# A change to a kernel

A Trainium2 kernel in raw Bass. Each change is traced through the code before it is run; then its result is given, and at the end why.

## The inputs

From the reference program:

~~~python
D_MODEL = 1024
BATCH = 1
SEQ = 512
DEPTH = 2
DEC_BATCH = 8
DEC_SEQ = 4
PAST_LEN = 1024
PAGE_SIZE = 128
N_ATTN_LAYERS = (DEPTH + 1) // 2
N_CONV_LAYERS = DEPTH // 2
A_WIDTH = D_MODEL // 2
HD_A = 64
H_A = A_WIDTH // (2 * HD_A)
DK_A = 2 * HD_A
DV_A = 2 * HD_A
B_WIDTH = D_MODEL - A_WIDTH
CONV_B_WIDTH = 31
C_WIDTH = D_MODEL
CONV_C_WIDTH = 3
IN_EVEN = 3 * A_WIDTH + 2 * B_WIDTH
N_GROUPS = 4
EXPERTS_PER_GROUP = 8
N_EXPERTS = N_GROUPS * EXPERTS_PER_GROUP
TOP_K_IN_GROUP = 2
F_EXPERT = 512
MOE_BLOCK = 128
Q_BLOCK = 128
ALIBI_MAX = 8.0
EPS = 1e-6
NEG_BIG = -1e30
kernel_name = 'hybrid_diffattn_conformer_shortconv_hmoe_step'
~~~

The reference program's inputs, by name, type and shape:

~~~text
x_prompt: float32 [1, 512, 1024]
x_sample: float32 [8, 4, 1024]
cache_k: float32 [1, 80, 128, 4, 128]
cache_v: float32 [1, 80, 128, 4, 128]
state_conv_b: float32 [1, 8, 30, 512]
state_conv_c: float32 [1, 8, 2, 1024]
page_table: int32 [8, 8]
c_prompt: float32 [1, 1024]
c_sample: float32 [8, 1024]
norm_mix_g: float32 [2, 1024]
norm_ffn_g: float32 [2, 1024]
w_ada: float32 [2, 1024, 6144]
b_ada: float32 [2, 6144]
w_in_a: float32 [1, 1024, 2560]
q_norm_g: float32 [1, 2, 64]
k_norm_g: float32 [1, 2, 64]
lam_q1: float32 [1, 64]
lam_k1: float32 [1, 64]
lam_q2: float32 [1, 64]
lam_k2: float32 [1, 64]
subln_g: float32 [1, 128]
convb_w: float32 [1, 31, 1, 512]
convb_b: float32 [1, 512]
convb_ln_g: float32 [1, 512]
convb_ln_b: float32 [1, 512]
w_out_a: float32 [1, 1024, 1024]
w_in_c: float32 [1, 1024, 3072]
convc_w: float32 [1, 3, 1, 1024]
w_out_c: float32 [1, 1024, 1024]
w_group: float32 [2, 1024, 4]
b_group: float32 [2, 4]
w_router: float32 [2, 1024, 32]
b_router: float32 [2, 32]
w_gate_up: float32 [2, 32, 1024, 1024]
w_down: float32 [2, 32, 512, 1024]
~~~

## The kernel

This version passes the check below. Parts that the changes do not touch are left out, as marked.

~~~python
from contextlib import ExitStack
import numpy as np
import concourse.bass as bass
from concourse import mybir
F32 = mybir.dt.float32
I32 = mybir.dt.int32
ALU = mybir.AluOpType
ACT = mybir.ActivationFunctionType
AX = mybir.AxisListType.X
P = 128
D = 1024
KD = D // P
TP, NSEQ, TS = 512, 8, 4
NS = NSEQ * TS
T = TP + NS
NT = TP // P + 1
LS = NT - 1
# ... lines 18 to 22 left out
E, G, EG = 32, 4, 8
FE = 512
CAP = 64
XC = 32
NB = 1 + 16
assert CAP + XC * (NB - 1) >= T
PAIRS = E // 2
XTRA = 2 * (2 * T // XC)
XR = -(-(E * CAP + (XTRA + NB - 1) * XC) // P) * P
BIG = 1e30
EPS = 1e-6
LAM_INIT = 0.2
NR = E + G
# ... lines 36 to 41 stand in the diff
    return EG * (n % G) + n // G
def constants():
    c = np.zeros((P, NC), np.float32)
    p = np.arange(P)
    turn = np.arange(E)
    c[:, C_ID:C_ID + P] = np.eye(P)
# ... lines 48 to 60 left out
def slot_numbers():
    return np.tile(np.arange(NB * CAP, dtype=np.float32), (P, 1))
# ... lines 63 to 81 left out
W_U, W_US, W_CV, W_V, W_RAW, W_SG = 0, 2168, 3256, 5432, 7992, 9528
W_N = W_SG + T
W_PT, W_E = W_RAW, W_CV
W_QB, W_S, W_KT, W_PS, W_OS, W_CM = 1216, 2240, 3296, 7992, 8568, 9592
W_RN = W_US
W_VP, W_CG, W_Y3, W_VS, W_VK, W_VN, W_ST = 0, 514, 1602, 2146, 2530, 2546, 3072
W_AP, W_BP, W_AS, W_BS = 4096, 5120, 6144, 7168
# ... lines 89 to 101 stand in the diff
            return ctx.enter_context(nc.sbuf_tensor(name, shape, dt))
        def sem(name):
# ... lines 104 to 112 stand in the diff
        wr = sb("wr", [P, 2, KD, NR])
        rb = sb("rb", [P, 2, NR])
        prm = sb("prm", [P, 289])
        qkg = sb("qkg", [P, 2, P])
        lamw = sb("lamw", [P, 8])
        cT = sb("cT", [P, KD, 32])
        st = sb("st", [P, 96])
# ... lines 120 to 124 left out
        ps = ctx.enter_context(nc.psum_tensor("ps", [P, 8, 512], F32))
        x_dram = nc.dram_tensor("x_rows", (XR, D), F32).ap()
        ident, ones, upper = C[:, C_ID:C_ID + P], C[:, C_ONE:C_ONE + P], C[:, C_UP:C_UP + P]
        epsc = C[:, C_EPS:C_EPS + 1]
        bT = prm[:, 0:96]
        gT = prm[:, 96:128].rearrange("p (n c) -> p n c", c=KD)
        cbb, lng, lnb, subg = prm[:, 128:132], prm[:, 132:136], prm[:, 136:140], prm[:, 140:141]
# ... lines 132 to 139 stand in the diff
            return v.rearrange(f"p ({' '.join(n)}) -> p {' '.join(n)}", **dict(zip(n, dims)))
        def bank(b, *dims, rows=P, at=0):
            v = ps[0:rows, b, at:at + int(np.prod(dims))]
            if len(dims) == 1:
                return v
            n = "abcd"[:len(dims)]
            return v.rearrange(f"p ({' '.join(n)}) -> p {' '.join(n)}", **dict(zip(n, dims)))
        uT, uS = w(W_U, 4, PAD + TP), w(W_US, 4, NSEQ, PAD + TS)
        cv, V, raw, sg = w(W_CV, 4, T), w(W_V, NT, 512), w(W_RAW, 3, 512), w(W_SG, T)
        hflat = Hb[:, :, :].rearrange("p a b -> p (a b)")
        QT = hflat[:, 0:H * T].rearrange("p (h t) -> p h t", h=H)
        KT = hflat[:, H * T:2 * H * T].rearrange("p (h t) -> p h t", h=H)
# ... lines 152 to 161 stand in the diff
            at = 2 * i + k
            r = P if i < LS else NS
            if i < 2:
                return hflat[0:r, D * at:D * at + D]
            if i < LS:
                return W[0:r, D * (at - 4):D * (at - 4) + D]
            return tflat[0:r, D * (1 + k):D * (2 + k)]
        def store_rows(eng, at, y, done_sem, parts=2):
            r, n = P // parts, D // parts
            for z in range(parts):
                eng.dma_start(x_dram[at, n * z:n * z + n], y[r * z:r * z + r, :]).then_inc(done_sem, 16)
        SMP_U, SMP_QKV, SMP_WO, SMP_IN = 0, 2, (5, 13), 7
        smp_rows = (W[0:P, W_RB:W_RB + 512], W[0:P, W_RB + 512:W_RB + 1024], sq)
        smp_rows_wo = (W[0:P, W_GS + D:W_GS + D + 512], W[0:P, 3072:3584])
        smp_done = [W[0:P, at:at + 4 * 3 * NS].rearrange("p (q s t) -> p q s t", q=4, s=3) for at in (W_RB + 1024, W_RB)]
        def rows(i):
            return P if i < LS else NS
        def toks(i):
# ... lines 180 to 186 stand in the diff
            "params_in x_in page_in c_tr c_ev smp_mm smp_ok ada_mm row_ok row_tr prm_tr lam_sum lam_exp ada_ev "
            "u_mm u_sig u_ok u_state st_tr st_ev conv un_ok uo_tr uo_ev "
            "tok_mm tok_copy tok_sq tok_ss tok_root tok_n tok_g tok_tr tok_ev kv_out "
            "bias_in at_s at_b at_m at_e at_p at_tr at_pt at_o at_ov "
            "sp_q sp_kt sp_eva sp_evd sp_s sp_new sp_d sp_exp sp_pt sp_ptev sp_ov sp_oev sp_ot sp_h "
            "on_sq on_mm on_root on_ok ln_mm ln_x ln_sq ln_root ln_n out_dma "
            "bch_mm cg_ok z_ok vs_in vs_tr vs_ok vo_tr vo_ok dve carried rows_set pad_set c_in misc_in route_in").split()}
# ... lines 194 to 206 stand in the diff
        steps = [(c, k) for c in range(4) for k in range(BW + 1)]
        WITH_U, WITH_QK = 18, 8
        def conv_done(c, k):
# ... lines 210 to 222 stand in the diff
            def link(ins):
                n[0] += 1
                ins.then_inc(S[name], 1)
                eng.wait_ge(S[name], n[0])
            return link
        def meet(eng, k):
            eng.drain().then_inc(phase_end, 1)
            eng.wait_ge(phase_end, 4 * (k + 1))
        def done(l, n):
            return n + (E * l + AHEAD + 1)
        def pdone(l, p):
            return p + (PAIRS * l + AHEAD + 1)
        def further(eng, l, e, one_pass, ways=(4, 4)):
            passes = eng.value_load(tab[l][0:1, 0, bass.ds(e, 1)], min_val=1, max_val=NB)
            def some(ways, first, before):
                with eng.Fori(0, ways[0]) as i:
# ... lines 239 to 244 left out
                    eng.nop()
            with eng.If(passes > 1):
                before = eng.value_load(tab[l][0:1, 1, bass.ds(e, 1)], min_val=0, max_val=XTRA - 1)
# ... lines 248 to 262 stand in the diff
        @block.sync
        def _(sp):
            def load(s, src):
                sp.dma_start(ring[:, s, :].rearrange("p (k n) -> p k n", k=KD), src).then_inc(slot_in[s], 16)
# ... lines 267 to 273 left out
            for s, col in enumerate((3, 4, 0, 1, 2)):
                if s >= 2:
                    sp.wait_ge(S["ada_mm"], s - 1)
                load(s, wina[:, :, 512 * col:512 * col + 512])
            sp.wait_ge(S["ada_mm"], ADA0)
            ada_load(ADA0)
            wouta = a["w_out_a"][0].rearrange("(k p) n -> p k n", p=P)
            for l in range(2):
                for dst, src in ((rb[:, l, 0:G], a["b_group"][l:l + 1, :].to_broadcast([P, G])),
# ... lines 283 to 285 left out
                    sp.dma_start(dst, src).then_inc(S["route_in"], 16)
            sp.wait_ge(S["page_in"], 16)
            ck = a["cache_k"][0].rearrange("n r h d -> n r (h d)")
            cvd = a["cache_v"][0].rearrange("n r h d -> n r (h d)")
            def cache(s, n, src):
                for g in range(NPG):
                    page = sp.value_load(pgt[0:1, n * NPG + g:n * NPG + g + 1], min_val=0, max_val=a["cache_k"].shape[1] - 1)
                    sp.dma_start(ring[:, s, 512 * g:512 * g + 512], src[page, :, :]).then_inc(slot_in[s], 16)
            sp.wait_ge(S["u_mm"], 4)
            cache(0, 0, ck)
            cache(1, 1, ck)
            for n in range(ADA0 + 1, ADA):
                if n < ADA0 + 4:
                    sp.wait_ge(S["tok_mm"], NT * (n - ADA0))
                else:
                    sp.wait_ge(S["ada_mm"], n - 3)
                ada_load(n)
            sp.wait_ge(S["ada_mm"], ADA - 3)
            load(5, wouta[:, :, 0:512])
            sp.wait_ge(S["ada_mm"], ADA)
            load(4, wouta[:, :, 512:1024])
            for n in range(2, NSEQ):
                sp.wait_ge(S["sp_kt"], 8 * (n - 1))
                cache(n % 2, n, ck)
            for n in (6, 7):
                sp.wait_ge(S["sp_kt"], 8 * (n + 1))
                cache(n % 2, n, cvd)
            def experts(l):
                gu = a["w_gate_up"][l].rearrange("e (k p) n -> e p k n", p=P)
# ... lines 315 to 321 stand in the diff
                        sp.wait_ge(S["sp_ov"], (6, 7, 5, 8)[s])
                    elif l == 0:
                        layer_wait(sp, 0, "wo_mm", NT if s == 5 else 2 * NT)
                    elif s < 2:
                        layer_wait(sp, 1, "wo_mm", NT * (s + 1))
# ... lines 327 to 357 stand in the diff
                    yield k
            experts(0)
            winc = a["w_in_c"][0].rearrange("(k p) n -> p k n", p=P)
            for j in range(2):
                if j:
                    for i in range(NT):
                        sp.wait_ge(y_in[i], 32)
# ... lines 365 to 368 left out
            sp.wait_ge(S["bch_mm"], 4)
# ... lines 370 to 373 left out
        def _(pe):
            mm, tr = nc.tensor.matmul, nc.tensor.transpose
# ... lines 376 to 387 left out
            def ada_product(n, b):
                pe.wait_ge(slot_in[ada_slot(n)], ada_in(n))
# ... lines 390 to 399 left out
            for n in range(ADA0):
# ... lines 401 to 403 left out
                if n == 0:
# ... lines 405 to 407 left out
                    tr(ps[:, 6, 165:289], W[0:124, 2 * P:3 * P], ident[0:124, 0:124]).then_inc(S["prm_tr"], 1)
# ... lines 409 to 440 left out
            def spread(l, n, src, b0, at=W_RA):
                for c in range(KD):
                    mm(ps[:, b0 + c // 4, P * (c % 4):P * (c % 4) + P], src[:, c, 0:1].to_broadcast([P, P]), ident,
                       start=True, stop=True)
                layer_wait(pe, l, "rep_ok", n)
                for c in range(KD):
                    x = mm(ps[0:NS, b0 + 2 + c // 4, P * (c % 4):P * (c % 4) + P], w(at, KD, NS)[:, c, :], ident,
                           start=True, stop=True)
                return x
# ... lines 450 to 637 left out
            def values(i):
                n = order_v[i]
                if n < 6:
                    pe.wait_ge(v_in[n % 2], seq * (n // 2) + seq)
                    s = 2 + n % 2
                else:
                    pe.wait_ge(slot_in[n % 2], 5 * seq + 16)
# ... lines 645 to 698 left out
            mm(ps[:, 4, 0:H * NS], ones, sq[:, 0:H * NS], start=True, stop=True).then_inc(S["on_mm"], 1)
# ... lines 700 to 702 left out
            spread(0, 3, mod(0, 2), 0).then_inc(L["gate_mm"], 1)
# ... lines 704 to 706 left out
            def ffn(l, k0):
                layer_wait(pe, l, "wo_mul", 2 * NT)
                def logits(i):
                    layer_wait(pe, l, "ev2a", min(2 * i + 2, 2 * LS + 1))
# ... lines 711 to 713 left out
                    if i == LS:
                        x.then_inc(L["lg_mm"], 1)
                if l == 0:
                    pe.wait_ge(S["route_in"], 128)
                for i in range(LS):
                    layer_wait(pe, l, "h_ok", i + 1)
# ... lines 720 to 727 left out
                layer_wait(pe, l, "h_ok", NT)
                for c in range(KD):
                    x = tr(ps[:, 4, NS * c:NS * c + NS], Hb[0:NS, LS, P * c:P * c + P], ident[0:NS, 0:NS])
                x.then_inc(L["tr2"], 1)
                logits(LS - 1)
                logits(LS)
                layer_wait(pe, l, "r_ok", 1)
# ... lines 735 to 745 stand in the diff
                    x.then_inc(signal, 1)
                def h_turns(src, j, signal):
# ... lines 748 to 785 stand in the diff
                        x.then_inc(F["products"], 1)
                        pe.wait_ge(F["dve"], c * 4 - 2)
                        pe.wait_ge(M["ht_ok"], done(l, n - 2))
# ... lines 789 to 825 stand in the diff
            h_spreads(1)
            layer_wait(pe, 1, "bc_ev", 8)
            for j, i in enumerate(in_turn):
                pe.wait_ge(L["xn_d"], per_layer["xn_d"] + j + 1)
                if i == LS:
                    for c in range(KD):
                        x = tr(ps[:, 7, NS * c:NS * c + NS], Hb[0:NS, LS, P * c:P * c + P], ident[0:NS, 0:NS])
# ... lines 833 to 843 left out
            for c in range(KD):
                x = tr(ps[:, 7, 16 * c:16 * c + 16], w(W_ST, D, rows=16)[:, P * c:P * c + P], ident[0:16, 0:16])
            x.then_inc(S["vs_tr"], 1)
            pe.wait_ge(S["vs_ok"], 1)
            for c in range(KD):
                if c >= 2:
                    pe.wait_ge(S["z_ok"], c - 1)
                for s in range(3):
                    r = 3 * (c // 4) + s
                    if c % 4 == 0:
                        pe.wait_ge(slot_in[r], in0[r] + 16 * PAIRS + 16)
                        if s:
                            pe.wait_ge(S["smp_ok"], SMP_IN + r)
                        sample_strips(3, hT, r)
                    ws = tile8(r)[:, :, P * (c % 4):P * (c % 4) + P]
                    for k in range(KD):
                        x = mm(ps[:, 4 * (c % 2) + s, :], ws[:, k, :], hT[:, k, 0:TP], start=(k == 0), stop=(k == KD - 1))
# ... lines 861 to 873 left out
            spread(1, 3, mod(1, 2), 4).then_inc(L["gate_mm"], 1)
# ... lines 875 to 878 left out
        def _(act):
            fn = nc.scalar.activation
            def copy(out, src, **k):
                return fn(out, src, ACT.Copy, **k)
            def ld(dst, src, name="params_in"):
                act.dma_start(dst, src).then_inc(S[name], 16)
            for n in ("xa_ok", "silu_ok", "y_ok"):
                act.sem_inc(M[n], AHEAD)
            for j in range(2):
                act.sem_inc(y_out[j], 32)
# ... lines 889 to 892 left out
            act.dma_start(X[:, 0:4, :], a["x_prompt"][0].rearrange("(i p) d -> p i d", p=P)).then_inc(S["x_in"], 16)
            act.dma_start(X[0:NS, LS, :], a["x_sample"].rearrange("s t d -> (s t) d")).then_inc(S["x_in"], 16)
# ... lines 895 to 904 left out
            fn(W[0:9, W_C:W_C + D], W[0:9, W_C:W_C + D], ACT.Silu).then_inc(S["c_ev"], 1)
            act.wait_ge(S["c_tr"], 1)
            copy(cT[:, :, 0:9], bank(7, KD, 9)).then_inc(S["c_ev"], 1)
# ... lines 908 to 913 left out
            def ada_row(n, b, at):
                act.wait_ge(S["ada_mm"], n + 1)
                copy(w(at, 512), ps[:, b, :]).then_inc(S["row_ok"], 1)
# ... lines 917 to 922 left out
            def rms(l, r):
# ... lines 924 to 927 left out
                root(st[:, 8:8 + NT], st[:, 0:NT], D).then_inc(L[f"rms{r}_root"], 1)
            def h_rows(l):
                layer_wait(act, l, "bc_mm", 1)
                for n, at in enumerate((W_AP, W_AS, W_BP, W_BS)):
                    r = NS if n % 2 else P
                    for z in range(2):
                        copy(w(at + 512 * z, 512, rows=r), ps[0:r, 2 * n + z, :]).then_inc(L["bc_ev"], 1)
            def norm(l):
# ... lines 936 to 941 left out
                for i in range(2):
                    fn(Hb[:, i, :], X[:, i, :], ACT.Copy, scale=st[:, 16 + i:17 + i]).then_inc(L["xn_a"], 1)
            def norm_ev(l):
                for c in range(0, KD, 2):
                    layer_wait(act, l, "tr1", c + 1)
                    fn(hT[:, c, 0:TP], ps[:, c % 4, :], ACT.Identity, scale=scT[:, l, c, 0:1],
                       bias=mod(l, 0)[:, c, 0:1]).then_inc(L["ev1a"], 1)
            def sample_row(n, b, to):
                act.wait_ge(S["smp_mm"], n + 1)
                copy(to, ps[:, b, :]).then_inc(S["smp_ok"], 1)
            def gates(l, name, to=w(W_G, D), to_s=w(W_GS, D, rows=NS), b=4):
                layer_wait(act, l, name + "_mm", 1)
                for z in range(2):
                    copy(to[:, 512 * z:512 * z + 512], ps[:, b + z, :]).then_inc(L[name + "_ev"], 1)
                    copy(to_s[:, 512 * z:512 * z + 512], ps[0:NS, b + 2 + z, :]).then_inc(L[name + "_ev"], 1)
# ... lines 957 to 1015 left out
            for c in range(4):
# ... lines 1017 to 1019 left out
                fn(w(W_RAW, 2, T)[:, c % 2, :], cv[:, c, :], ACT.Square).then_inc(S["ln_sq"], 1)
            act.wait_ge(S["ln_mm"], 5)
            root(sg[:, 0:TP], ps[:, 2, :], 512).then_inc(S["ln_root"], 1)
            root(sg[:, TP:T], ps[:, 3, 0:NS], 512).then_inc(S["ln_root"], 1)
# ... lines 1024 to 1049 left out
            for u in range(4 * H):
# ... lines 1051 to 1057 left out
                copy(w(W_PT, 4, TP)[:, 0:i + 1, P * i:P * i + P], bank(4 + u % 2, i + 1, P)).then_inc(S["at_pt"], 1)
                if i == 3:
# ... lines 1060 to 1062 left out
                    copy(hT[:, h, 0:TP], ps[:, 6, :]).then_inc(S["at_ov"], 1)
                    act.wait_ge(S["at_ov"], h + 1)
                    fn(sq, hT[:, h, 0:TP], ACT.Square).then_inc(S["on_sq"], 1)
# ... lines 1066 to 1072 left out
            def keys(n, qs):
                for q in qs:
# ... lines 1075 to 1077 left out
                    copy(w(W_KT, 2 * H, 512)[:, q, :], ps[:, 4, :]).then_inc(S["sp_eva"], 1)
# ... lines 1079 to 1081 left out
            def weights(g):
# ... lines 1083 to 1085 left out
                copy(w(W_PS, 64 * NPG), ps[:, 3, :]).then_inc(S["sp_ptev"], 1)
                copy(w(W_PS + 64 * NPG, 64, rows=NS), ps[0:NS, 2, 64:128]).then_inc(S["sp_ptev"], 1)
            def values(i):
# ... lines 1089 to 1091 left out
                copy(w(W_OS, 2, 512)[:, i % 2, :], ps[:, 6 + i % 2, :]).then_inc(S["sp_oev"], 1)
# ... lines 1093 to 1107 left out
            fn(sq[:, 0:H * NS].rearrange("p (h t) -> p h t", h=H), hT[:, 0:H, TP:T], ACT.Square).then_inc(S["on_sq"], 1)
            act.wait_ge(S["on_mm"], H + 1)
            root(w(W_RN, H * NS), ps[:, 4, 0:H * NS], 2 * HD).then_inc(S["on_root"], 1)
            h_rows(0)
# ... lines 1112 to 1117 stand in the diff
                    r = rows(i)
                    layer_wait(act, l, "wo_add", NT + i + 1)
                    fn(w(W_SC, D, rows=r), X[0:r, i, :], ACT.Square, accum_out=st[0:r, i:i + 1]).then_inc(L["rms2_sum"], 1)
                    layer_wait(act, l, "rms2_sum", i + 1)
                    root(st[0:r, 8 + i:9 + i], st[0:r, i:i + 1], D).then_inc(L["rms2_root"], 1)
                for i in range(LS):
                    for z in range(2):
                        layer_wait(act, l, "tr2", 2 * i + z + 1)
                        copy(hT[:, 4 * z:4 * z + 4, toks(i)], bank(2 * (i % 2) + z, 4, P)).then_inc(L["ev2a"], 1)
                layer_wait(act, l, "tr2", 2 * LS + 1)
                copy(hT[:, :, TP:T], bank(4, KD, NS)).then_inc(L["ev2a"], 1)
# ... lines 1129 to 1144 stand in the diff
                        fn(hh2, ps[:, 2 + j, 0:P], ACT.Silu).then_inc(F["act"], 1)
# ... lines 1146 to 1151 stand in the diff
                    carry(act)
                    fn(hh[:, j, :], ps[:, 2 + j, 0:256], ACT.Silu).then_inc(M["silu_ok"], 1)
                    if nxt is not None:
                        pair_turned(*nxt)
                    act.wait_ge(M["down_mm"], done(l, n))
                    act.wait_ge(y_out[j], p * 32 + (32 * PAIRS * l + 32))
                    carry(act)
                    copy(yh[:, j, :], ps[:, 5 + j, :]).then_inc(M["y_ok"], 1)
# ... lines 1160 to 1167 stand in the diff
                ya = y_pair(i, 0)
                fn(ya, ya, ACT.Copy, scale=wts[0:rows(i), 0, i:i + 1]).then_inc(L["y_w1"], 1)
            def norm_tile(j):
                i, r = in_turn[j], rows(in_turn[j])
                layer_wait(act, 0, "y_add", j + 1)
                fn(Hb[0:r, i, :], X[0:r, i, :], ACT.Square, accum_out=st[0:r, i:i + 1]).then_inc(L["rms1_sum"], 1)
                layer_wait(act, 1, "rms1_sum", j + 1)
                root(st[0:r, 8 + i:9 + i], st[0:r, i:i + 1], D).then_inc(L["rms1_root"], 1)
            ffn(0, 6)
            for j in range(2):
                act.wait_ge(y_out[j], 32 * PAIRS + 32)
# ... lines 1179 to 1184 left out
            act.dma_start(w(W_ST, D, rows=16), a["state_conv_c"][0].rearrange("s t c -> (s t) c")).then_inc(S["vs_in"], 16)
            for c in range(0, KD, 2):
                layer_wait(act, 1, "tr1", c + 2)
                fn(hT[:, c, 0:TP], ps[:, c, :], ACT.Identity, scale=scT[:, 1, c, 0:1],
                   bias=mod(1, 0)[:, c, 0:1]).then_inc(L["ev1a"], 1)
            for c in range(KD):
# ... lines 1191 to 1197 left out
                copy(g[:, 0:TP], ps[:, 4 * (c % 2) + 1, :]).then_inc(S["cg_ok"], 1)
                if c % 4 == 0:
                    copy(smp_done[c // 4], bank(7 if c < 4 else 3, 4, 3, NS)).then_inc(S["cg_ok"], 1)
            meet(act, 7)
            act.wait_ge(S["vo_tr"], 1)
            for z in range(2):
                copy(tflat[0:2, 512 * z:512 * z + 512], ps[0:2, z, :]).then_inc(S["vo_ok"], 1)
                copy(tflat[0:NS, D + 512 * z:D + 512 * z + 512], ps[0:NS, 2 + z, :]).then_inc(S["vo_ok"], 1)
            act.wait_ge(S["vo_ok"], 4)
            act.dma_start(o["conv_c_prompt"][0, 0], tflat[0:2, 0:D]).then_inc(S["out_dma"], 16)
            for s in range(NSEQ):
                act.dma_start(o["conv_c_sample"][0, s], tflat[TS * s + 2:TS * s + 4, D:2 * D]).then_inc(S["out_dma"], 16)
# ... lines 1210 to 1214 left out
            for j, i in enumerate(in_turn):
                layer_wait(act, 1, "y_add", j + 1)
                dst = o["y_prompt"][0, toks(i), :] if i < LS else o["y_sample"].rearrange("s t d -> (s t) d")
                act.dma_start(dst, X[0:rows(i), i, :]).then_inc(S["out_dma"], 16)
            act.wait_ge(S["out_dma"], 304 + 16 * NT)
        @block.vector
        def _(dve):
# ... lines 1222 to 1441 left out
                v.tensor_copy(w(at, KD, NSEQ, TS), b3(src[:, :, 1:9], TS)).then_inc(L["rep_ok"], 1)
# ... lines 1443 to 1458 left out
            stt(out=hT[:, 0:H, TP:T], in0=hT[:, 0:H, TP:T], scalar=subg, in1=rn, op0=ALU.mult, op1=ALU.mult).then_inc(
# ... lines 1460 to 1463 left out
            def out_mul(l):
                layer_wait(dve, l, "gate_ev", 4)
                for u in range(2 * NT):
# ... lines 1467 to 1470 left out
                    tt(w(W_YB, 2, 512, rows=rows(i))[:, u % 2, :], ps[0:rows(i), u % 4, :],
                       w((W_G if i < LS else W_GS) + 512 * z, 512, rows=rows(i)), ALU.mult).then_inc(L["wo_mul"], 1)
# ... lines 1473 to 1475 left out
            def ffn(l, k0):
# ... lines 1477 to 1492 left out
                layer_wait(dve, l, "lg_mm", 1)
# ... lines 1494 to 1518 left out
                tt(cum[:, NT, :], cum[:, NT - 1, :], cc[:, NT - 1, :], ALU.add).then_inc(L["r_ok"], 1)
                link(tt(st[:, 56:76].rearrange("p (i g) -> p i g", g=G), lg[:, :, 0:G], b3(gm, G), ALU.subtract))
                link(tt(st[:, 76:81], v2, v1, ALU.subtract))
                v.tensor_copy(st[:, 86:87], st[:, 80:81]).then_inc(L["r_dif"], 1)
                layer_wait(dve, l, "cnt_mm", 1)
# ... lines 1524 to 1539 left out
                v.tensor_copy(idx[:, :, :].rearrange("p k i -> p (k i)"), st[:, 24:24 + 2 * NT]).then_inc(L["idx_ok"], 1)
                link(ts(tab[l][:, 0, :], ex[0:1, 16:48], 1.0, None, ALU.add))
                link(tt(late[:, 0:1], late[:, 0:1], pa[:, 47:48], ALU.add))
                v.tensor_copy(tab[l][:, 1, :], bef[0:1, :]).then_inc(L["bounds"], 1)
                layer_wait(dve, l, "r_exp", 1)
                gs, w1, w2 = st[:, 81:86], wts[:, 0, :], wts[:, 1, :]
                link(v.tensor_reduce(gs, st[:, 56:76].rearrange("p (i g) -> p i g", g=G), AX, ALU.add))
                link(stt(out=w1, in0=st[:, 76:81], scalar=1.0, in1=gs, op0=ALU.add, op1=ALU.mult))
                link(v.reciprocal(w1, w1))
                link(tt(w2, w1, st[:, 76:81], ALU.mult))
# ... lines 1550 to 1561 stand in the diff
                        v.tensor_copy(flat(xT2), ps[:, 0, 0:KD * XC]).then_inc(F["dve"], 1)
                        dve.wait_ge(F["act"], c)
                        carry(dve)
                        tt(hh2, hh2, ps[:, 2 + j, P:2 * P], ALU.mult).then_inc(F["dve"], 1)
                        dve.wait_ge(F["products"], c * 4 + 3)
                        v.tensor_copy(flat(hhT2), ps[:, 4 + 3 * j, 0:P]).then_inc(F["dve"], 1)
                        dve.wait_ge(F["products"], c * 4 + 4)
                        dve.wait_ge(F["stored"], c * 64)
                        carry(dve)
                        v.tensor_copy(yh2, ps[:, 5 + j, 0:256]).then_inc(F["dve"], 1)
                    further(dve, l, n, one_pass)
                    dve.wait_ge(M["silu_ok"], done(l, n))
                    tt(hh[:, j, :], hh[:, j, :], ps[:, 2 + j, 256:512], ALU.mult).then_inc(M["h_ok"], 1)
                    if nxt is not None:
                        pair_turned(*nxt)
                    dve.wait_ge(M["ht_mm"], done(l, n))
# ... lines 1578 to 1591 stand in the diff
                layer_wait(dve, 1, "rms1_root", j + 1)
                link(v.reciprocal(st[0:r, 16 + i:17 + i], st[0:r, 8 + i:9 + i]))
                ts(Hb[0:r, i, :], X[0:r, i, :], st[0:r, 16 + i:17 + i], None, ALU.mult).then_inc(L["xn_d"], 1)
# ... lines 1595 to 1597 left out
            for j in range(NT):
# ... lines 1599 to 1601 left out
                if j == 1:
# ... lines 1603 to 1605 left out
                    tt(hs, hs, b3(mod(1, 0)[:, :, 1:9], TS), ALU.add).then_inc(L["ev1d"], 1)
# ... lines 1607 to 1616 left out
            for c in range(KD):
# ... lines 1618 to 1633 left out
                tt(zT[:, c, TP:T], y3[:, TP:T], smp_done[c // 4][:, c % 4, 0, :], ALU.mult).then_inc(S["z_ok"], 1)
# ... lines 1635 to 1641 left out
        def _(pool):
            g = nc.gpsimd
            meet(pool, 0)
            for u in range(2 * NT):
# ... lines 1646 to 1649 left out
                g.tensor_tensor(rv, rv, qkg[0:r, u // NT:u // NT + 1, :].to_broadcast([r, H, P]), ALU.mult).then_inc(
# ... lines 1651 to 1666 left out
            def cache(n):
                for k in range(NPG):
                    page = pool.value_load(pgt[0:1, n * NPG + k:n * NPG + k + 1], min_val=0,
                                           max_val=a["cache_v"].shape[1] - 1)
                    pool.dma_start(ring[:, 2 + n % 2, 512 * k:512 * k + 512], cvp[page, :, :]).then_inc(v_in[n % 2], 16)
# ... lines 1672 to 1690 left out
            def ffn(l, k0):
                layer_wait(pool, l, "h_ok", NT)
                layer_wait(pool, l, "idx_ok", 1)
                for i in range(NT):
                    for k in range(2):
                        g.indirect_dma_start(out=x_dram, out_offset=bass.IndirectOffsetOnAxis(
                            ap=idx[0:rows(i), k, i:i + 1], axis=0), in_=Hb[0:rows(i), i, :], in_offset=None,
                            bounds_check=XR - 1, oob_is_err=False).then_inc(L["disp"], 16)
# ... lines 1699 to 1705 stand in the diff
                        pool.dma_start(xg2, x_dram[bass.ds(c * XC + (E * CAP - XC), XC), :]).then_inc(F["gathered"], 16)
                    further(pool, l, n, one_pass)
                each_expert(pool, step)
                for j in range(2):
                    pool.wait_ge(y_out[j], 32 * PAIRS * (l + 1) + 32)
# ... lines 1711 to 1746 left out
~~~

## The check

Each version is built for the chip and then run in the instruction-level simulator with its race detector on. The run must end, and the outputs must be finite and agree with the reference within bounds. A version can fail by a data race, a semaphore race, a deadlock, NaN or inf, wrong values, a read of memory that it has not written, or a refusal by the build. The simulator fills memory that was never written with NaN and refuses most reads of bytes that still belong to an earlier tile. The race detector takes semaphore waits and drains, with what follows from them, as order. Queue order serves between TensorE's matmuls and transposes, except in the row-tile case below; on another engine it does not order a compute instruction's write after an earlier compute instruction's read, whatever the distance. It also counts as data races, when nothing orders them, two engines on one PSUM bank and 32-partition quadrant, reads included; two matmuls from different row tiles of one tiling mode into one bank and quadrant; and two Pool instructions in which different Q7 cores both read or both write the same 16 partitions, the cores being counted from each operand's start partition. A wait on an engine's compute instruction covers its earlier compute instructions. Most reads of SBUF or PSUM bytes last written under another tensor's name are refused, padding included.

## Change 1, to the kernel above

~~~diff
--- before.py
+++ after.py
@@ -36,6 +36,7 @@
 MODS = 6
 SLOT = 4096
 NSLOT = 6
+NRING = 9
 C_ID, C_ONE, C_UP, C_I32, C_I32M, C_GRPM, C_I32N, C_ROW, C_FAR, C_PASS, C_EPS, C_SUM, NC = (
     np.cumsum([0, P, P, P, E, E, E, NT * E, E, E, NB - 1, 1, 32]).tolist())
 def expert_of(n):
@@ -89,13 +90,18 @@
 R_LG, R_ME, R_HOT, R_CC, R_CUM, R_T, R_M2, R_PR, R_MH, R_TH, R_EX = (
     2048, 2232, 2392, 2712, 2872, 3064, 3224, 3384, 3544, 3864, 4376)
 assert R_TH + E * (NB - 1) <= R_EX
-W_XG, W_XT, W_HH, W_HT, W_Y = 0, 2048, 4096, 4608, 5120
-W_XG2, W_XT2, W_HH2, W_HT2, W_Y2, W_G2 = 6144, 7168, 7680, 7936, 8192, 8704
+M_HB, M_HT, M_W = 0, NT * D, NT * D + KD * T
+M_XG, M_XT, M_Y = M_HB, M_HB + 1024, M_HB + 4096
+M_HH, M_HHT, M_XT2, M_HH2, M_HHT2, M_Y2, M_END = M_HT, M_HT + 512, M_HT + 1024, M_HT + 1280, M_HT + 1408, M_HT + 1536, M_HT + 1792
+M_SLOT = (M_END + SLOT, M_END + 2 * SLOT, M_END)
+W_G2, T_G2S = 8704, 3072
 W_ROW = 2048
 W_AR = W_US + 512
 W_G, W_YB, W_SC, W_GS = 0, 1024, 2048, 8192
 W_RA, W_RB = 9760, 8448
-assert W_RA + KD * NS <= W_N and W_RB + KD * NS <= W_G2 and R_EX + 6 * 48 <= W_BP and W_G2 + D <= W_RA
+assert W_RA + KD * NS <= W_N and W_RB + KD * NS <= W_G2 and R_EX + 6 * 48 <= W_BP
+assert M_W + W_G2 + D <= M_SLOT[1] + SLOT <= M_W + W_RA and M_SLOT[1] <= M_W + W_G2 and M_W + R_EX + 6 * 48 <= M_SLOT[1]
+assert M_SLOT[2] <= M_HT + T_G2S and M_HT + T_G2S + D <= M_W
 def hybrid_step(nc, a, o):
     with ExitStack() as ctx:
         def sb(name, shape, dt=F32):
@@ -104,9 +110,10 @@
             return ctx.enter_context(nc.semaphore(name))
         ring = sb("ring", [P, NSLOT, SLOT])
         X = sb("X", [P, NT, D])
-        Hb = sb("Hb", [P, NT, D])
-        hT = sb("hT", [P, KD, T])
-        W = sb("W", [P, W_N])
+        M_ = sb("M", [P, M_W + W_N])
+        Hb = M_[:, M_HB:M_HT].rearrange("p (a b) -> p a b", a=NT)
+        hT = M_[:, M_HT:M_W].rearrange("p (c t) -> p c t", c=KD)
+        W = M_[:, M_W:M_W + W_N]
         C = sb("C", [P, NC])
         modT = sb("modT", [P, 2 * MODS * KD, 9])
         scT = sb("scT", [P, 4, KD, 9])
@@ -132,8 +139,8 @@
         ccw = prm[:, 141:165].rearrange("p (w c) -> p w c", c=KD)
         cbw = prm[:, 165:289].rearrange("p (w c) -> p w c", c=4)
         neglam = lamw[:, 4:5]
-        def w(at, *dims, rows=P):
-            v = W[0:rows, at:at + int(np.prod(dims))]
+        def w(at, *dims, rows=P, of=W, base=0):
+            v = of[0:rows, base + at:base + at + int(np.prod(dims))]
             if len(dims) == 1:
                 return v
             n = "abcd"[:len(dims)]
@@ -152,10 +159,14 @@
         sq = hflat[:, 2 * H * T:2 * H * T + 512]
         zT = hflat[:, 0:KD * T].rearrange("p (c t) -> p c t", c=KD)
         vS, vK, vN = w(W_VS, KD, NSEQ, 2 + TS), w(W_VK, KD, 2), w(W_VN, KD, NS)
-        xg, xT = w(W_XG, 2, D), w(W_XT, 2, KD, P)
-        hh, hhT, yh = w(W_HH, 2, 256), w(W_HT, 2, 2, P), w(W_Y, 2, 512)
-        xg2, xT2 = w(W_XG2, D, rows=XC), w(W_XT2, KD, XC)
-        hh2, hhT2, yh2 = w(W_HH2, P), w(W_HT2, 4, XC), w(W_Y2, 256)
+        def m(at, *dims):
+            return w(at - M_W, *dims, of=M_, base=M_W)
+        xg, xT = m(M_XG, D), m(M_XT, 3, KD, P)
+        hh, hhT, yh = m(M_HH, 2, 256), m(M_HHT, 2, 2, P), m(M_Y, 2, 512)
+        xg2, xT2 = X[XC:2 * XC, LS, :], m(M_XT2, KD, XC)
+        hh2, hhT2, yh2 = m(M_HH2, P), m(M_HHT2, 4, XC), m(M_Y2, 256)
+        def slot(s):
+            return ring[:, s, :] if s < NSLOT else M_[:, M_SLOT[s - NSLOT]:M_SLOT[s - NSLOT] + SLOT]
         tflat = hT[:, :, :].rearrange("p c t -> p (c t)")
         in_turn = (LS,) + tuple(range(LS))
         def y_pair(i, k):
@@ -180,7 +191,7 @@
             return slice(P * i, P * i + rows(i))
         def mod(l, m):
             return modT[:, MODS * KD * l + KD * m:MODS * KD * l + KD * m + KD, :]
-        slot_in = [sem(f"slot_in{s}") for s in range(NSLOT)]
+        slot_in = [sem(f"slot_in{s}") for s in range(NRING)]
         v_in = [sem(f"v_in{j}") for j in range(2)]
         phase_end = sem("phase_end")
         S = {n: sem(n) for n in (
@@ -194,13 +205,14 @@
         per_layer = dict(rms1_sum=NT, rms1_root=1, rms1_inv=1, rms2_sum=NT, rms2_root=NT, xn_a=2, xn_d=3, tr1=KD + 1,
                          ev1a=4, ev1d=5, gate_mm=1, gate_ev=4, wo_mm=2 * NT, wo_mul=2 * NT, wo_add=2 * NT, bc_mm=1,
                          bc_ev=8, rep_ok=4, h_ok=NT, disp=32 * NT, tr2=2 * LS + 1, ev2a=2 * LS + 1, lg_mm=1,
-                         r_dif=1, r_exp=1, r_ok=1, cnt_mm=1, idx_ok=1, bounds=1, gate2_mm=1,
+                         r_dif=1, r_exp=1, r_ok=1, cnt_mm=1, idx_ok=1, bounds=1, gate2_mm=2,
                          gate2_ev=4, y_w1=NT, y_add=NT)
         L = {n: sem(n) for n in per_layer}
         def layer_wait(eng, l, name, n):
             eng.wait_ge(L[name], per_layer[name] * l + n)
         M = {n: sem("m_" + n) for n in "xt_mm xa_ok xd_ok g0_mm gu_mm silu_ok h_ok ht_mm ht_ok down_mm y_ok".split()}
-        x_in, y_out = ([sem(f"{n}{j}") for j in range(2)] for n in ("x_rows_in", "y_rows_out"))
+        x_in = sem("x_rows_in")
+        y_out = [sem(f"y_rows_out{j}") for j in range(2)]
         y_in = [sem(f"y_pair_in{i}") for i in range(NT)]
         F = {n: sem("f_" + n) for n in "gathered products act dve stored".split()}
         AHEAD = 2
@@ -210,13 +222,14 @@
             return steps.index((c, k)) + 1
         order_v = (0, 1, 2, 3, 4, 6, 7, 5)
         seq = 16 * NPG
-        in0 = [16 + 5 * seq] * 2 + [112, 112, 128, 112]
+        in0 = [16 + 5 * seq] * 2 + [112, 112, 128, 112] + [0] * 3
         ADA, ADA0 = 4 * NSLOT, 4
         def ada_slot(n):
             return 2 + n if n < ADA0 else (5, 2, 3, 4)[n % 4]
         def ada_in(n):
             return 16 if n < ADA0 else 16 * (n // 4 + 1 + (n % 4 > 0))
-        in1 = [in0[s] + 16 * PAIRS + (32 if s < 2 else 16) for s in range(NSLOT)]
+        in_layer = [16 * len(range(s // 3, E, 3)) for s in range(NRING)]
+        in1 = [in0[s] + in_layer[s] + (32 if s < 2 else 16 if s < NSLOT else 0) for s in range(NRING)]
         base_in = [in0, in1]
         def linker(eng, name):
             n = [0]
@@ -248,15 +261,15 @@
                 some(ways, 1, before)
                 eng.nop()
             eng.nop()
-        def each_expert(eng, step):
-            def quad(q, last=False):
-                step(4 * q, 0, 2 * q, 0)
-                step(4 * q + 1, 1, 2 * q, 0, nxt=(1, q, 2 * q + 1))
-                step(4 * q + 2, 0, 2 * q + 1, 1)
-                step(4 * q + 3, 1, 2 * q + 1, 1, nxt=None if last else (0, q + 1, 2 * q + 2))
-            with eng.Fori(0, E // 4 - 1) as q:
-                quad(q)
-            quad(E // 4 - 1, last=True)
+        def each_expert(eng, step, between=lambda: None):
+            with eng.Fori(0, E // 6) as q:
+                for i in range(0, 6, 2):
+                    p = 3 * q + i // 2
+                    step(6 * q + i, 0, p, i // 2, (i % 3, 2 * q + i // 3), first=True)
+                    step(6 * q + i + 1, 1, p, i // 2, ((i + 1) % 3, 2 * q + (i + 1) // 3), nxt=((i // 2 + 1) % 3, p + 1))
+            between()
+            step(E - 2, 0, PAIRS - 1, 0, (0, E // 3))
+            step(E - 1, 1, PAIRS - 1, 0, (1, E // 3))
         def carry(eng):
             eng.sem_inc(S["carried"], 1)
         block = ctx.enter_context(nc.Block())
@@ -315,7 +328,7 @@
                 dn = a["w_down"][l].rearrange("e (k p) n -> e p k n", p=P)
                 def part(e, j, k):
                     src = gu[e, :, 4 * k:4 * k + 4, :] if k < 2 else dn[e, :, :, :]
-                    sp.dma_start(ring[:, 3 * j + k, :].rearrange("p (k n) -> p k n", k=4), src).then_inc(
+                    sp.dma_start(slot(3 * j + k).rearrange("p (k n) -> p k n", k=4), src).then_inc(
                         slot_in[3 * j + k], 16)
                 for s in range(NSLOT):
                     if l == 0 and s < 4:
@@ -327,31 +340,22 @@
                     else:
                         sp.wait_ge(S["bch_mm"], 4 * (s // 3 + 1))
                     part(EG * (s // 3), s // 3, s % 3)
-                def rows_in(p, j):
-                    sp.wait_ge(M["xt_mm"], pdone(l, p - 2))
-                    sp.dma_start(xg[:, j, :], x_dram[bass.ds(P * p, P), :]).then_inc(x_in[j], 16)
-                def step(n, j, e, pair=None):
-                    sp.wait_ge(M["g0_mm"], done(l, n))
-                    part(e, j, 0)
-                    sp.wait_ge(M["gu_mm"], done(l, n))
-                    part(e, j, 1)
-                    if pair is not None:
-                        rows_in(*pair)
-                    sp.wait_ge(M["down_mm"], done(l, n))
-                    part(e, j, 2)
-                layer_wait(sp, l, "disp", 32 * NT)
-                rows_in(0, 0)
-                rows_in(1, 1)
-                step(0, 0, 2 * EG, pair=(2, 0))
-                def quad(q, last=False):
-                    step(4 * q + 1, 1, 3 * EG + q)
-                    step(4 * q + 2, 0, q + 1, pair=(2 * q + 3, 1))
-                    step(4 * q + 3, 1, EG + q + 1)
-                    step(4 * q + 4, 0, 2 * EG + q + 1, pair=None if last else (2 * q + 4, 0))
-                with sp.Fori(0, 6) as q:
-                    quad(q)
-                quad(6, last=True)
-                step(E - 3, 1, E - 1)
+                layer_wait(sp, l, "h_ok", NT)
+                layer_wait(sp, l, "lg_mm", 1)
+                part(2 * EG, 2, 1)
+                part(2 * EG, 2, 2)
+                layer_wait(sp, l, "bounds", 1)
+                part(2 * EG, 2, 0)
+                def step(q, i):
+                    n, e = 12 * q + i, EG * ((i + 3) % G) + 3 * q + (i + 3) // G
+                    for k, name in enumerate(("g0_mm", "gu_mm", "down_mm")):
+                        sp.wait_ge(M[name], done(l, n))
+                        part(e, i % 3, k)
+                with sp.Fori(0, 2) as q:
+                    for i in range(12):
+                        step(q, i)
+                for i in range(E - 3 - 24):
+                    step(2, i)
             def slots_done(l, n):
                 for k, name in enumerate(("g0_mm", "gu_mm", "down_mm")):
                     sp.wait_ge(M[name], done(l, n))
@@ -735,11 +739,10 @@
                 mm(ps[:, 6, 0:E * NT + E], ones, w(R_CUM, E * NT + E), start=True, stop=False, skip_group_check=True)
                 mm(ps[:, 6, 0:E * NT], upper, w(R_CC, E * NT), start=False, stop=True, skip_group_check=True).then_inc(
                     L["cnt_mm"], 1)
-                spread(l, 4, mod(l, 5), 0).then_inc(L["gate2_mm"], 1)
                 meet(pe, k0)
-                def gate_up(xt, j, half, signal):
+                def gate_up(xt, j, group, half, signal):
                     for k in range(4 * half, 4 * half + 4):
-                        at = ring[:, 3 * j + half, D * (k % 4):D * (k % 4) + D].rearrange("p (g f) -> p g f", g=2)
+                        at = slot(3 * group + half)[:, D * (k % 4):D * (k % 4) + D].rearrange("p (g f) -> p g f", g=2)
                         for z in range(2):
                             x = mm(ps[CAP * z:CAP * z + CAP, 2 + j, :], xt[:, k, :], at[:, :, 256 * z:256 * z + 256],
                                    start=(k == 0), stop=(k == KD - 1))
@@ -748,38 +751,39 @@
                     for k in range(2):
                         x = tr(ps[:, 4 + 3 * j, P * k:P * k + P], src[:, P * k:P * k + P], ident)
                     x.then_inc(signal, 1)
-                def down(ht, j, signal):
+                def down(ht, j, group, signal):
                     for k in range(FE // P):
                         for z in range(2):
                             at = D * k + 512 * z
                             x = mm(ps[CAP * z:CAP * z + CAP, 5 + j, :], ht[:, k % 2, CAP * (k // 2):CAP * (k // 2) + CAP],
-                                   ring[:, 3 * j + 2, at:at + 512], start=(k == 0), stop=(k == FE // P - 1))
+                                   slot(3 * group + 2)[:, at:at + 512], start=(k == 0), stop=(k == FE // P - 1))
                     x.then_inc(signal, 1)
-                def pair_turns(lane, count, p):
-                    pe.wait_ge(x_in[lane], count * 16 + (16 * (PAIRS // 2) * l + 16))
+                def pair_turns(lane, p):
+                    pe.wait_ge(x_in, p * 16 + (16 * PAIRS * l + 16))
                     pe.wait_ge(M["xa_ok"], pdone(l, p - 1))
                     pe.wait_ge(M["xd_ok"], pdone(l, p - 1))
                     carry(pe)
                     for k in range(KD):
-                        x = tr(ps[:, k // 4, P * (k % 4):P * (k % 4) + P], xg[:, lane, P * k:P * k + P], ident)
+                        x = tr(ps[:, k // 4, P * (k % 4):P * (k % 4) + P], xg[:, P * k:P * k + P], ident)
                     x.then_inc(M["xt_mm"], 1)
-                def landed(j, k, p):
-                    pe.wait_ge(slot_in[3 * j + k], p * 16 + (base_in[l][3 * j + k] + 16))
-                def step(n, j, p, lane, nxt=None):
+                def step(n, j, p, lane, home, first=False, nxt=None):
+                    group, turn = home
+                    def landed(k):
+                        pe.wait_ge(slot_in[3 * group + k], turn * 16 + (base_in[l][3 * group + k] + 16))
                     def one_pass(c):
                         pe.wait_ge(F["gathered"], c * 16)
                         pe.wait_ge(M["xa_ok"], pdone(l, p))
                         carry(pe)
                         for k in range(KD):
-                            x = tr(ps[:, 0, XC * k:XC * k + XC], xg2[:, P * k:P * k + P], ident[0:XC, 0:XC])
+                            x = tr(ps[:, 0, XC * k:XC * k + XC], xg2[:, P * k:P * k + P], ident[XC:2 * XC, XC:2 * XC])
                         x.then_inc(F["products"], 1)
                         pe.wait_ge(F["dve"], c * 4 - 3)
                         pe.wait_ge(M["h_ok"], done(l, n - 2))
                         for half in range(2):
-                            landed(j, half, p)
+                            landed(half)
                             carry(pe)
                             for k in range(4 * half, 4 * half + 4):
-                                at = ring[:, 3 * j + half, D * (k % 4):D * (k % 4) + D].rearrange("p (g f) -> p g f", g=2)
+                                at = slot(3 * group + half)[:, D * (k % 4):D * (k % 4) + D].rearrange("p (g f) -> p g f", g=2)
                                 for z in range(4):
                                     x = mm(ps[XC * z:XC * z + XC, 2 + j, 0:256], xT2[:, k, :], at[:, :, P * z:P * z + P],
                                            start=(k == 0), stop=(k == KD - 1))
@@ -789,37 +793,51 @@
                         tr(ps[:, 4 + 3 * j, 0:P], hh2, ident).then_inc(F["products"], 1)
                         pe.wait_ge(F["dve"], c * 4 - 1)
                         pe.wait_ge(M["y_ok"], done(l, n - 2))
-                        landed(j, 2, p)
+                        landed(2)
                         for k in range(4):
                             for z in range(4):
                                 at = D * k + 256 * z
                                 x = mm(ps[XC * z:XC * z + XC, 5 + j, 0:256], hhT2[:, k, :],
-                                       ring[:, 3 * j + 2, at:at + 256], start=(k == 0), stop=(k == 3))
+                                       slot(3 * group + 2)[:, at:at + 256], start=(k == 0), stop=(k == 3))
                         x.then_inc(F["products"], 1)
                     further(pe, l, n, one_pass, ways=(2, 2, 2, 2))
                     pe.wait_ge(M["xa_ok"], pdone(l, p))
                     pe.wait_ge(M["xd_ok"], pdone(l, p))
                     pe.wait_ge(M["h_ok"], done(l, n - 2))
                     xt = xT[:, lane, :, CAP * j:CAP * j + CAP]
-                    landed(j, 0, p)
+                    landed(0)
                     carry(pe)
-                    gate_up(xt, j, 0, M["g0_mm"])
-                    landed(j, 1, p)
+                    gate_up(xt, j, group, 0, M["g0_mm"])
+                    landed(1)
                     carry(pe)
-                    gate_up(xt, j, 1, M["gu_mm"])
+                    gate_up(xt, j, group, 1, M["gu_mm"])
                     if nxt is not None:
                         pair_turns(*nxt)
                     pe.wait_ge(M["h_ok"], done(l, n))
                     pe.wait_ge(M["ht_ok"], done(l, n - 2))
                     carry(pe)
                     h_turns(hh[:, j, :], j, M["ht_mm"])
-                    landed(j, 2, p)
+                    landed(2)
                     pe.wait_ge(M["ht_ok"], done(l, n))
                     pe.wait_ge(M["y_ok"], done(l, n - 2))
                     carry(pe)
-                    down(hhT[:, j], j, M["down_mm"])
-                pair_turns(0, 0, 0)
-                each_expert(pe, step)
+                    down(hhT[:, j], j, group, M["down_mm"])
+                def second_gate():
+                    pe.wait_ge(M["xa_ok"], pdone(l, PAIRS - 1))
+                    pe.wait_ge(M["xd_ok"], pdone(l, PAIRS - 1))
+                    for c in range(KD):
+                        x = mm(ps[:, c // 4, P * (c % 4):P * (c % 4) + P], mod(l, 5)[:, c, 0:1].to_broadcast([P, P]), ident,
+                               start=True, stop=True)
+                    x.then_inc(L["gate2_mm"], 1)
+                    layer_wait(pe, l, "rep_ok", 4)
+                    layer_wait(pe, l, "gate2_ev", 2)
+                    for c in range(KD):
+                        x = mm(ps[0:NS, c // 4, P * (c % 4):P * (c % 4) + P], w(W_RA, KD, NS)[:, c, :], ident,
+                               start=True, stop=True)
+                    x.then_inc(L["gate2_mm"], 1)
+                    layer_wait(pe, l, "gate2_ev", 4)
+                pair_turns(0, 0)
+                each_expert(pe, step, second_gate)
             ffn(0, 6)
             for n in ("h_ok", "ht_ok", "y_ok"):
                 pe.wait_ge(M[n], done(0, E - 1))
@@ -1112,6 +1130,8 @@
             gates(0, "gate", b=0)
             meet(act, 5)
             def ffn(l, k0):
+                def rows_in(p):
+                    act.dma_start(xg, x_dram[bass.ds(P * p, P), :]).then_inc(x_in, 16)
                 for n in range(2):
                     sample_row(SMP_WO[l] + n, 4 + n, smp_rows_wo[n])
                 for i in range(NT):
@@ -1129,16 +1149,17 @@
                 layer_wait(act, l, "r_dif", 1)
                 fn(st[:, 56:76], st[:, 56:76], ACT.Exp)
                 fn(st[:, 76:81], st[:, 76:81], ACT.Exp).then_inc(L["r_exp"], 1)
-                gates(l, "gate2", w(W_G2, D), tflat[0:NS, 0:D], 0)
+                layer_wait(act, l, "disp", 32 * NT)
+                rows_in(0)
                 meet(act, k0)
                 def flat(x):
                     return x.rearrange("p a b -> p (a b)")
-                def pair_turned(lane, count, p):
+                def pair_turned(lane, p):
                     act.wait_ge(M["xt_mm"], pdone(l, p))
                     act.wait_ge(M["gu_mm"], done(l, 2 * p - 3))
                     carry(act)
                     copy(flat(xT[:, lane, 0:4, :]), ps[:, 0, :]).then_inc(M["xa_ok"], 1)
-                def step(n, j, p, lane, nxt=None):
+                def step(n, j, p, lane, home, first=False, nxt=None):
                     def one_pass(c):
                         act.wait_ge(F["products"], c * 4 + 2)
                         carry(act)
@@ -1146,6 +1167,9 @@
                         act.wait_ge(F["dve"], c * 4)
                         carry(act)
                         store_rows(act, bass.ds(c * XC + (E * CAP - XC), XC), yh2, F["stored"], 4)
+                    if first:
+                        carry(act)
+                        rows_in(p + 1)
                     further(act, l, n, one_pass)
                     act.wait_ge(M["gu_mm"], done(l, n))
                     act.wait_ge(M["ht_mm"], done(l, n - 2))
@@ -1160,8 +1184,15 @@
                     act.wait_ge(M["y_ok"], done(l, n))
                     carry(act)
                     store_rows(act, bass.ds(CAP * n, CAP), yh[:, j, :], y_out[j])
-                pair_turned(0, 0, 0)
-                each_expert(act, step)
+                def second_gate():
+                    for z in range(2):
+                        layer_wait(act, l, "gate2_mm", 1)
+                        copy(w(W_G2 + 512 * z, 512), ps[:, z, :]).then_inc(L["gate2_ev"], 1)
+                    for z in range(2):
+                        layer_wait(act, l, "gate2_mm", 2)
+                        copy(tflat[0:NS, T_G2S + 512 * z:T_G2S + 512 * z + 512], ps[0:NS, z, :]).then_inc(L["gate2_ev"], 1)
+                pair_turned(0, 0)
+                each_expert(act, step, second_gate)
             def combine(l, j):
                 i = in_turn[j]
                 act.wait_ge(y_in[i], 32 * (l + 1))
@@ -1550,12 +1581,12 @@
                 meet(dve, k0)
                 def flat(x):
                     return x.rearrange("p a b -> p (a b)")
-                def pair_turned(lane, count, p):
+                def pair_turned(lane, p):
                     dve.wait_ge(M["xt_mm"], pdone(l, p))
                     dve.wait_ge(M["gu_mm"], done(l, 2 * p - 3))
                     carry(dve)
                     v.tensor_copy(flat(xT[:, lane, 4:8, :]), ps[:, 1, :]).then_inc(M["xd_ok"], 1)
-                def step(n, j, p, lane, nxt=None):
+                def step(n, j, p, lane, home, first=False, nxt=None):
                     def one_pass(c):
                         dve.wait_ge(F["products"], c * 4 + 1)
                         carry(dve)
@@ -1578,14 +1609,14 @@
                     dve.wait_ge(M["down_mm"], done(l, n - 2))
                     carry(dve)
                     v.tensor_copy(flat(hhT[:, j]), ps[:, 4 + 3 * j, 0:256]).then_inc(M["ht_ok"], 1)
-                pair_turned(0, 0, 0)
+                pair_turned(0, 0)
                 each_expert(dve, step)
             def combine(l, j):
                 i, r = in_turn[j], rows(in_turn[j])
                 ya, yb, xv = y_pair(i, 0), y_pair(i, 1), X[0:rows(in_turn[j]), in_turn[j], :]
                 layer_wait(dve, l, "y_w1", j + 1)
                 link(stt(out=ya, in0=yb, scalar=wts[0:r, 1, i:i + 1], in1=ya, op0=ALU.mult, op1=ALU.add))
-                link(tt(ya, ya, w(W_G2, D) if i < LS else tflat[0:NS, 0:D], ALU.mult))
+                link(tt(ya, ya, w(W_G2, D) if i < LS else tflat[0:NS, T_G2S:T_G2S + D], ALU.mult))
                 tt(xv, xv, ya, ALU.add).then_inc(L["y_add"], 1)
             def norm_tile(j):
                 i, r = in_turn[j], rows(in_turn[j])
@@ -1699,7 +1730,7 @@
                 layer_wait(pool, l, "disp", 32 * NT)
                 layer_wait(pool, l, "bounds", 1)
                 meet(pool, k0)
-                def step(n, j, p, lane, nxt=None):
+                def step(n, j, p, lane, home, first=False, nxt=None):
                     def one_pass(c):
                         pool.wait_ge(F["products"], c * 4 - 3)
                         carry(pool)
~~~

### Trace

1. Hunks in order.
   - Constants: NRING=9; arena offsets M_*, M_SLOT, T_G2S and new asserts.
   - Allocation: Hb, hT and W become views of one tensor M.
   - `w` gains of/base. `m` gives new places for xg (one buffer), xT (three lanes), hh, hhT, yh and the small-pass buffers; xg2 moves to `X[XC:2*XC, LS, :]`; `slot(s)` maps slots 6 to 8 into M.
   - Semaphores: slot_in has 9, x_in is one semaphore, gate2_mm counts 2.
   - `in0`, `in_layer`, `in1`: new load counts per slot.
   - `each_expert`: five trips of six experts, then `between`, then two.
   - SP: rows_in leaves, group 2 is loaded, steps use groups of three.
   - PE: the gate2 spread leaves the router part; slots go by group; transposes use `ident[XC:2*XC, ...]`; `second_gate` on banks 0 and 1.
   - ACT: rows_in arrives; gate2 moves into `second_gate`.
   - DVE and Pool: signatures, and T_G2S in `combine`.

2. Offsets. NT*D = 5120 and KD*T = 4352, so M_HT = 5120 and M_W = 9472. W_N = 9528+544 = 10072, so M has 19544 words, the old sum of Hb, hT and W. xg is 0..1024, xT 1024..4096, yh 4096..5120. hh starts at 5120 and M_END = 6912. Slot 8 is 6912..11008, slot 6 is 11008..15104, slot 7 is 15104..19200. W_G2 ends at 9472+9728 = 19200, below W_RA at 19232. The asserts hold and SBUF does not grow.

3. Does any view break the tensor-name rule? Hb, hT, W and the new buffers are all slices of M, so a reuse stays under one name. `X` is a separate tensor; xg2 takes partitions 32..63 of tile LS, where the printed accesses to that tile use `0:NS` = 0..31. Pool's DMA writes all of xg2 before `F["gathered"]`. Closed.

4. Legality of the xg2 transposes: data and identity both start at partition 32, and `ident[32:64, 32:64]` is an identity. They go to bank 0 from row tile 32. The neighbours in that bank, `pair_turns` among them, use all 128 rows. `pe.wait_ge(M["xa_ok"], pdone(l, p))` precedes them, and `pe.wait_ge(F["dve"], c * 4 - 3)` follows them. The other printed 32-row transposes go to banks 4 and 7. Closed.

5. Expert numbering. `home` for n = 6q+i is (i%3, 2q+i//3), that is (n%3, n//3). First trip: n=0 gives (0,0), n=5 gives (2,1). Trip q=2: n=15 gives (0,5). Last: 30 gives (0,10), 31 gives (1,10). SP at n=12q+i loads `EG*((i+3)%G)+3q+(i+3)//G`, which is expert_of(n+3), into group n%3. n=0 loads turn 3, n=12 loads turn 15, and the tail 24..28 loads 27..31. Groups 0, 1 and 2 thus receive 11, 11 and 10 loads, agreeing with `in_layer` = 176, 176, 160. `landed` for group 0 at turn 10 asks base+176, which is reached.

6. Do the first loads of slots 6 to 8 race with the router? Slots 7 and 8 wait for h_ok NT and lg_mm. By then the PE has read hT for the logits and the h rows W_AP to W_BS have served Hb. Slot 6 covers W 1536..5632, which holds the R_ area up to 4664; its load waits for `bounds`. DVE raises that after cnt_mm and after the last printed uses of R_ data; later printed lines work in st and wts. No conflict in the printed lines.

7. xg with one buffer: ACT issues `rows_in(p + 1)` in pair p's first step, after its own `pair_turned(p)` waited on xt_mm for p, so the PE has finished xg. `rows_in(0)` waits for disp 32*NT, so the scatters have read Hb. The last call is p=14, loading pair 15. x_in then counts 16 per pair, as `p * 16 + (16 * PAIRS * l + 16)` asks. xT's lane returns after three pairs, and `gu_mm` for 2p-3 covers experts 2p-6 and 2p-5. Closed.

8. `second_gate`: the PE writes banks 0 and 1 after xa_ok and xd_ok for pair 15. ACT copies into W_G2 (slot 7) and T_G2S (slot 8) after gate2_mm, which follows down of expert 29, the last reader of group 2. The second product waits for gate2_ev 2 and W_RA lies outside every slot. Counts are 2 and 4 per layer. Closed.

9. The y rows of tile LS go to tflat 1024..3072, which now overlaps yh2 at tflat 1536..1792. The gather also needs those stores complete in DRAM. The deciding lines of Pool after y_out are left out; no fault is claimed.

10. Which other waits use the old count of PAIRS loads per slot? The removed scheme gave each of six slots E/2 = 16 loads per layer. `in1` was altered from `in0[s] + 16 * PAIRS + ...` to `in0[s] + in_layer[s] + ...`. The layer 1 projection on the PE still has `pe.wait_ge(slot_in[r], in0[r] + 16 * PAIRS + 16)`, with r = 3*(c//4)+s, and no hunk touches it.
   - At c=0, s=0, r=0 the wait asks in0[0] + 256 + 16 = in0[0] + 272.
   - Layer 0 now gives slot 0 eleven loads: in0[0] + 176. The w_in_c load brings in0[0] + 192.
   - `in1` allows slots 0 and 1 one further load, reaching 208. It is still 64 short.

11. Could later loads supply the rest? For layer 1, slots 0 and 1 wait `layer_wait(sp, 1, "wo_mm", NT * (s + 1))`, and slots 2 to 5 wait `S["bch_mm"], 4 * (s // 3 + 1)`. SP also stops at `sp.wait_ge(S["bch_mm"], 4)` after w_in_c. The bch products come from the very loop whose c=0 wait is unmet, and layer 1's wo_mm lies beyond it on the PE queue. SP is one queue, so no later load overtakes. In addition slots 1 to 5 fall short too at s=1, s=2 and c=4. PE waits for SP, and SP waits for PE.

12. Weighing. Layer 0 traces cleanly in the printed lines: counts, slots and buffers agree. The stale wait is certain on every schedule: 272 above in0 is asked, and at most 192 can arrive before the PE moves. It stops the PE at the start of the layer 1 projection, with every engine waiting behind it. The forecast is a hang.

Verdict before the run: it deadlocks (chance of passing: 3 in 100).

### Result

The version deadlocked.

~~~text
DeadlockException: Deadlock detected!
simulate(): machine quiescent with 58 timeline(s) still parked — deadlock:
  core 0 I-13002: parked on SemWait { wait: SyncWait { sync_type: semaphore, id: 181, ant_name: Some("cg_ok"), wait_mode: sem_ge_imm, wait_value: Some(2), wait_reg: None }, receive_overhead_ns: 7 }
  core 0 I-15703: parked on SemWait { wait: SyncWait { sync_type: semaphore, id: 111, ant_name: Some("phase_end"), wait_mode: sem_ge_imm, wait_value: Some(32), wait_reg: None }, receive_overhead_ns: 8 }
  core 0 I-1587: parked on SemWait { wait: SyncWait { sync_type: semaphore, id: 180, ant_name: Some("bch_mm"), wait_mode: sem_ge_imm, wait_value: Some(4), wait_reg: None }, receive_overhead_ns: 0 }
[cut]
~~~

## Trying a fix

Steps 10 and 11 found this fault: the parked `bch_mm` 4 is SP's wait, `cg_ok` 2 and `phase_end` 32 its followers. The PE's own line is cut. The wait must count `in_layer[r]`; no other printed slot wait keeps the old count.

~~~diff
--- before.py
+++ after.py
@@ -870,5 +870,5 @@
                     r = 3 * (c // 4) + s
                     if c % 4 == 0:
-                        pe.wait_ge(slot_in[r], in0[r] + 16 * PAIRS + 16)
+                        pe.wait_ge(slot_in[r], in0[r] + in_layer[r] + 16)
                         if s:
                             pe.wait_ge(S["smp_ok"], SMP_IN + r)
~~~

Each of slots 0 to 5 gets eleven loads in layer 0, so the wait asks `in0[r]` + 192, exactly the count once the `w_in_c` load has landed; the expert loads alone give 176, so it cannot pass early. `in1` already agrees. The risk is what the hang hid: layer 1's first run over the new slots in `M`, and left-out waits of its output projection. The printed counts there agree, so a pass is likelier than not. Chance of passing: 80 in 100.

The patched version passed the check.

The pass confirms that the count in that one wait was the fault; the patched version was not run on a chip. The patch cures it and adds no wait. Naming SP as the engine parked on `bch_mm` 4 is likely, not shown, since the message names no engine and many PE, ACT and DVE lines are left out.

## Why change 1 failed

The rule that decides comes from the code: a `wait_ge` above every count that can be reached before it is passed never ends. A chip would hang too; the Trainium skill's page on debugging hangs lists unsatisfiable semaphore waits as a cause.

Before the change each of slots 0 to 5 took sixteen expert loads per layer, 256, and 16 for w_in_c, so the old constant was met exactly.

The trace in hindsight. The forecast was right. Steps 10 and 11 decided it, and they hold: 272 above `in0` asked, at most 192 able to arrive, and SP held until TensorE moves.

Recounted: M has 5120 + 4352 + 10072 = 19544 words; groups 0, 1 and 2 get 11, 11 and 10 loads; 272 - 208 = 64 by the count in `in1`, and 272 - 192 = 80 by what can arrive before the PE moves.

Step 9 rested on left-out lines, and step 6 closed only for the printed ones. The pass of the patched version settles both as far as the simulator checks; no second fault showed.

To carry over. When a change alters how many increments a semaphore receives, search the whole kernel for every wait on it that keeps the old count, here `16 * PAIRS`, including waits in later phases that the diff leaves untouched.
